# A change to a kernel

A Trainium2 kernel in Tile. Each change is traced through the code before it is run; then its result is given, and at the end why.

## The inputs

From the reference program:

~~~python
D_MODEL = 1024
BATCH = 1
SEQ = 512
DEPTH = 2
N_MIXERS = 2
DA_HEADS = 8
DA_HEAD_DIM = D_MODEL // DA_HEADS // 2
DA_V_DIM = 2 * DA_HEAD_DIM
ROPE_THETA = 10000.0
Q_BLOCK = 128
CONV_WIDTH = 31
D_FF_DENSE = 2816
N_EXPERTS = 8
TOP_K = 2
D_FF_EXPERT = 3584
MOE_BLOCK = 128
EPS = 1e-6
N_EVEN = (DEPTH + 1) // 2
N_ODD = DEPTH // 2
kernel_name = "hybrid_diffattn_conformer_moe_adaln"
_first_inputs = setup_inputs
_narrow_inputs = setup_inputs
~~~

The reference program's inputs, by name, type and shape:

~~~text
x: float32 [1, 512, 1024]
c: float32 [1, 1024]
positions: int32 [1, 512]
w_ada: float32 [2, 1024, 6144]
b_ada: float32 [2, 6144]
norm_mix_g: float32 [2, 1024]
norm_ffn_g: float32 [2, 1024]
attn_w_qkv: float32 [1, 1024, 3072]
attn_w_o: float32 [1, 1024, 1024]
lam_q1: float32 [1, 64]
lam_k1: float32 [1, 64]
lam_q2: float32 [1, 64]
lam_k2: float32 [1, 64]
attn_subln_g: float32 [1, 128]
conv_w_pw1: float32 [1, 1024, 2048]
conv_b_pw1: float32 [1, 2048]
conv_w_dw: float32 [1, 31, 1024]
conv_b_dw: float32 [1, 1024]
conv_ln_g: float32 [1, 1024]
conv_ln_b: float32 [1, 1024]
conv_w_pw2: float32 [1, 1024, 1024]
conv_b_pw2: float32 [1, 1024]
ffn_w_gate: float32 [1, 1024, 2816]
ffn_w_up: float32 [1, 1024, 2816]
ffn_w_down: float32 [1, 2816, 1024]
moe_w_router: float32 [1, 1024, 8]
moe_w_gate: float32 [1, 8, 1024, 3584]
moe_w_up: float32 [1, 8, 1024, 3584]
moe_w_down: float32 [1, 8, 3584, 1024]
final_g: float32 [1024]
~~~

## The kernel

This version passes the check below. Parts that the changes do not touch are left out, as marked.

~~~python
import math
from contextlib import ExitStack
import concourse.bass as bass
import concourse.tile as tile
from concourse import mybir
from concourse.masks import make_identity, make_causal_mask, make_upper_triangular
from concourse._compat import with_exitstack
F32 = mybir.dt.float32
F32R = mybir.dt.float32r
BF16 = mybir.dt.bfloat16
I32 = mybir.dt.int32
U32 = mybir.dt.uint32
AF = mybir.ActivationFunctionType
ALU = mybir.AluOpType
AX = mybir.AxisListType
PSUM = bass.MemoryType.PSUM
P = 128
T = 512
NT = T // P
D = 1024
KD = D // P
NH = 8
FF = 2816
FE = 3584
NE = 8
CW = 31
PAD = CW - 1
EPS = 1e-6
LAMBDA_INIT = 0.8 - 0.6 * math.exp(-0.3 * 0)
OSC = 2.0 ** -20
UC = 2048
PE_TAPS = (6, 6, 6, 13)
POOL_TAPS = (8, 8, 8, 7)
NCH = FE // 256
SIZES = (128, 256, 320, 384, 512)
PASSES = ((128,), (256,), (320,), (256, 128), (256, 256))
R_NM, R_NF, R_ADA, R_PW1, R_DW, R_BDW, R_LNG, R_LNB, R_PW2, R_SUB = 0, 2, 4, 16, 18, 49, 50, 51, 52, 53
@with_exitstack
def body(ctx, tc, x, c, positions, w_ada, b_ada, norm_mix_g, norm_ffn_g, attn_w_qkv, attn_w_o,
         lam_q1, lam_k1, lam_q2, lam_k2, attn_subln_g, conv_w_pw1, conv_b_pw1, conv_w_dw, conv_b_dw,
         conv_ln_g, conv_ln_b, conv_w_pw2, conv_b_pw2, ffn_w_gate, ffn_w_up, ffn_w_down,
         moe_w_router, moe_w_gate, moe_w_up, moe_w_down, final_g, inv_freq, out, dbg=None):
    nc = tc.nc
    V, S, G, PE, SP = nc.vector, nc.scalar, nc.gpsimd, nc.tensor, nc.sync
    dbg = dbg or {}
    def pool(**kw):
        return tc.tile_pool(reuse_waits="tile", **kw)
    def opened(**kw):
        guard = pool(**kw)
        return guard, guard.__enter__()
    def close(*guards):
        for g in guards:
            g.__exit__(None, None, None)
    def mk(pl, shape, dt, tag, **kw):
        return pl.tile(shape, dt, tag=tag, name=tag, **kw)
    def mm(o, a, b, start, stop):
        PE.matmul(o, a, b, start=start, stop=stop)
    def mm3(o, ah, al, bh, bl, start, stop):
        mm(o, ah, bh, start, False)
        mm(o, ah, bl, False, False)
        mm(o, al, bh, False, stop)
    def lo(o, a, h):
        return V.tensor_tensor(o, a, h.bitcast(F32), op=ALU.subtract).ins
    def hilo(h, l, a):
        return S.copy(h, a).ins, lo(l, a, h)
    def stt(o, a, s, b, op0=ALU.mult, op1=ALU.add):
        V.scalar_tensor_tensor(o, a, s, b, op0, op1)
    def bcast(src, n):
        return bass.AP(tensor=src.tensor, offset=src.offset, ap=[[0, P], [1, n]])
    def dump(name, t):
        if name in dbg:
            SP.dma_start(dbg[name].rearrange("(k p) t -> p k t", p=P), t)
    cst = ctx.enter_context(pool(name="cst", bufs=1))
    dram = ctx.enter_context(tc.tile_pool(name="dram", bufs=1, space=bass.MemoryType.DRAM))
    rawA = ctx.enter_context(pool(name="rawA", bufs=1))
# ... lines 76 to 78 left out
    hpg, hp = opened(name="hp", bufs=1, side="right")
    raws = [mk(rawA, [P, UC], F32, f"raw{i}") for i in range(3)]
    wts = [(mk(wpA, [P, UC], F32R, f"wh{i}"), mk(wpA, [P, UC], F32R, f"wl{i}")) for i in range(2)]
    free = list(raws)
    def raw():
        return free.pop(0)
    def done(r):
        if any(r is q for q in raws):
            free.append(r)
    def tmp(dt=F32, n=T):
        return mk(tp, [P, n], dt, "tmp")
    def load_cols(w, c0, n, r=None):
        r = r or raw()
        SP.dma_start(r.rearrange("p (k f) -> p k f", f=n), w[:, c0:c0 + n].rearrange("(k p) f -> p k f", p=P))
        return r
    def load_rows(w, r0):
        r = raw()
        SP.dma_start(r.rearrange("p (j f) -> p j f", j=2), w[r0:r0 + 2 * P, :].rearrange("(j p) f -> p j f", p=P))
        return r
    def split(r, w):
        h, l = w
        hilo(h, l, r)
        done(r)
        return h, l
    ident = mk(cst, [P, P], F32, "ident")
    make_identity(nc, ident)
    onesf = mk(cst, [P, P], F32, "onesf")
    V.memset(onesf, 1.0)
    epst = mk(cst, [P, 1], F32, "epst")
    V.memset(epst, EPS)
    nbi = mk(cst, [P, NE], I32, "nbi")
    idx = mk(cst, [P, 32], I32, "idx")
    gsl = mk(cst, [P, 32], F32, "gsl")
    onesr = mk(cd, [P, P], F32R, "onesr")
    S.copy(onesr, onesf)
    identb = mk(cd, [P, P], BF16, "identb")
    V.tensor_copy(identb, ident)
    cmask = mk(cd, [P, P], BF16, "cmask")
    make_causal_mask(nc, cmask, -1e30)
    vec = mk(cd, [P, KD, 64], F32, "vec")
# ... lines 119 to 123 left out
    def mod(l, s):
        return mods[:, l, s * 8:(s + 1) * 8]
    def ada_load(l, g, h):
        return load_cols(w_ada[l, h * 512:(h + 1) * 512], g * 512, 512)
    def ada_half(acc, h, r):
        for k in range(4):
            w = r[:, k * 512:(k + 1) * 512]
            s = ca[:, h * 4 + k:h * 4 + k + 1]
            if h == 0 and k == 0:
                V.tensor_scalar(acc, w, s, None, ALU.mult)
            else:
                stt(acc, w, s, acc)
        done(r)
    def ada_bias(l, g, m):
        k0 = (g % 2) * 4
        V.tensor_tensor(mods[:, l, g * 4:(g + 1) * 4], m, vec[:, k0:k0 + 4, R_ADA + 6 * l + g // 2], op=ALU.add)
    def ada_end(l, g, acc, b):
        for j in range(4):
            PE.transpose(b[:, j, :], acc[:, j * P:(j + 1) * P], ident)
        m = mods[:, l, g * 4:(g + 1) * 4]
        V.reduce_sum(m, b, axis=AX.X)
        ada_bias(l, g, m)
    def make_a(i, l, s, row, ks=slice(0, KD)):
        stt(amod[:, i, ks], mod(l, s)[:, ks], 1.0, vec[:, ks, row], ALU.add, ALU.mult)
    HALVES = [slice(0, T // 2), slice(T // 2, T)]
    def rsqrt(acc, n, r=None, cs=HALVES):
        r, v, t, HALVES = r or tmp(), tmp(), tmp(), cs
        for c in HALVES:
            at["rsqrt"] = S.activation(r[:, c], acc[c.start * 2 // T][:, c], AF.Abs_reciprocal_sqrt, bias=epst, scale=1.0 / n).ins
        for c in HALVES:
            V.tensor_scalar(v[:, c], acc[c.start * 2 // T][:, c], -0.5 / n, -0.5 * EPS, ALU.mult, ALU.add)
        for c in HALVES:
            V.tensor_tensor(t[:, c], r[:, c], r[:, c], op=ALU.mult)
# ... lines 157 to 162 left out
    def table(func, after):
        S.activation(junk, after[:, 0:1], func, bias=epst, scale=0.0)
    sums = []
    def sq_acc(acc, src, k, n, parts=None, held=0):
        sh, sl, tq = tmp(F32R), tmp(F32R), tmp()
        parts = parts or (HALVES if k == n - 1 else [slice(0, T)])
        for c in parts:
            S.activation(tq[:, c], src[:, c], AF.Square)
            S.copy(sh[:, c], tq[:, c])
            lo(sl[:, c], tq[:, c], sh[:, c])
        if len(sums) > held:
            sq_mm(*sums.pop(0))
        sums.append((acc, sh, sl, k, n, parts))
        if k == n - 1 and not held:
            sq_mm(*sums.pop(0))
    def sq_mm(acc, sh, sl, k, n, parts):
        for a, c in zip(acc, HALVES):
            if any(c.start >= q.start and c.stop <= q.stop for q in parts):
                mm(a[:, c], onesr, sh[:, c], k == 0, False)
                mm(a[:, c], onesr, sl[:, c], False, k == n - 1)
    def modulate(k, t, b, c=slice(0, T)):
        S.activation(hH[:, k, c], t, AF.Identity, bias=b)
        stt(hL[:, k, c], t, b, hH[:, k, c].bitcast(F32), ALU.add, ALU.subtract)
    def norm_mod(k, rstd, ai, l, s, cs=None):
        t = tmp()
        for c in cs or ([slice(0, T)] if k else HALVES):
            stt(t[:, c], xT[:, k, c], amod[:, ai, k:k + 1], rstd[:, c], ALU.mult, ALU.mult)
            modulate(k, t[:, c], mod(l, s)[:, k:k + 1], c)
# ... lines 191 to 193 left out
    def bk(tag, shape=None):
        return mk(psA, shape or [P, 512], F32, tag, bufs={"pj": 3, "sc": 3, "tr": 2}[tag])
# ... lines 196 to 205 left out
    for r0, src in ((R_NM, norm_mix_g), (R_NF, norm_ffn_g), (R_ADA, b_ada.rearrange("l (s d) -> (l s) d", d=D)),
                    (R_PW1, conv_b_pw1.rearrange("o (s d) -> (o s) d", d=D)), (R_DW, conv_w_dw[0]),
                    (R_BDW, conv_b_dw), (R_LNG, conv_ln_g), (R_LNB, conv_ln_b), (R_PW2, conv_b_pw2)):
# ... lines 209 to 217 left out
    def load_early():
        while early and (early[0] in (0, 1, 2) or free):
            n = early.pop(0)
            if n in (0, 1, 2):
                pl, tag = places[n]
                first.append(load_cols(qkv, n * D, 256, mk(pl, [P, UC], F32, tag)))
            else:
                u0.append(ada_load(0, *n))
# ... lines 226 to 232 left out
    MAGIC = 12582912.0
# ... lines 234 to 254 left out
    S.activation(st, st, AF.Sqrt, bias=epst, scale=1.0 / D)
# ... lines 256 to 292 left out
    def first_mod(k0):
        make_a(0, 0, 1, R_NM, slice(k0, k0 + 4))
        for k in range(k0, k0 + 4):
            t = tmp()
            V.tensor_scalar(t, oT[:, k, :], amod[:, 0, k:k + 1], None, ALU.mult)
            modulate(k, t, mod(0, 0)[:, k:k + 1])
    def qk_split(r, w):
        h, l = w
        for s in range(2):
            rv = r.rearrange("p (k h s f) -> p s k h f", k=KD, h=4, s=2)[:, s]
            hs, ls = [w.rearrange("p (k s h f) -> p s k h f", k=KD, h=4, s=2)[:, s] for w in (h, l)]
            hilo(hs, ls, rv)
        done(r)
        return h, l
    def qk_mm(w, banks, s, ks):
        h, l = w
        for k in ks:
            cs = slice(k * 256 + s * P, k * 256 + (s + 1) * P)
            mm3(banks[s], h[:, cs], l[:, cs], hH[:, k, :], hL[:, k, :], k == 0, k == KD - 1)
    def rope_pack(which, banks, store):
        t = [tmp() for _ in range(4)]
        V.tensor_tensor(t[0], banks[0], cosT, op=ALU.mult)
        V.tensor_tensor(t[1], banks[1], sinT, op=ALU.mult)
        V.tensor_tensor(t[2], banks[1], cosT, op=ALU.mult)
        V.tensor_tensor(t[3], banks[0], sinT, op=ALU.mult)
# ... lines 318 to 330 left out
    def v_mm(w, t, ks, b):
        h, l = w
        for k in ks:
            ws, tt = slice(k * 256, (k + 1) * 256), slice(t * P, (t + 1) * P)
            mm3(b, hH[:, k, tt], hL[:, k, tt], h[:, ws], l[:, ws], k == 0, k == KD - 1)
    def new_v():
        return mk(ap, [P, NT, 256], F32R, "vh"), mk(ap, [P, NT, 256], F32R, "vl")
    def v_evac(vv, t, b):
        hilo(vv[0][:, t, :], vv[1][:, t, :], b)
# ... lines 340 to 366 left out
    def tr_step(q, s):
        jp, qb = divmod(s, NT)
        if qb == 0:
            q["a", jp] = mk(ap, [P, NT, T], F32R, "aTh"), mk(ap, [P, NT, T], F32R, "aTl")
        b = bk("tr", [P, NT, P])
        for kb in range(qb + 1):
            PE.transpose(b[:, kb, :], q["p", s][:, kb * P:(kb + 1) * P], ident)
        qs = slice(qb * P, (qb + 1) * P)
        hilo(*(a[:, 0:qb + 1, qs] for a in q["a", jp]), b[:, 0:qb + 1, :])
    def av_step(q, i, jp):
        aTh, aTl = q["a", jp]
        vh, vl = q["v"]
        b = bk("tr")
        for kb in range(NT):
            vs, qs = slice(jp * P, (jp + 1) * P), slice(kb * P, T)
            mm3(b[:, qs], vh[:, kb, vs], vl[:, kb, vs], aTh[:, kb, qs], aTl[:, kb, qs], kb == 0, kb == NT - 1)
        S.mul(oT[:, 2 * i + jp, :], b, OSC)
    def subln(i):
        big = float(2.0 ** 128 * OSC * OSC)
        ss = bk("tr", [P, 2, NT])
# ... lines 387 to 393 left out
        S.activation(r, v, AF.Abs_reciprocal_sqrt, scale=1.0 / P)
        V.tensor_tensor(w, r, r, op=ALU.mult)
# ... lines 396 to 405 left out
    def o_split(n):
        hilo(hH[:, n, :], hL[:, n, :], oT[:, n, :])
    def att_steps(q, i):
        def grp(*fs):
            return lambda: [f() for f in fs]
        sc = [lambda s=s: sc_step(q, s) for s in range(8)]
        tr = [lambda s=s: tr_step(q, s) for s in range(8)]
        av = [lambda jp=jp: av_step(q, i, jp) for jp in range(2)]
        return [sc[0], sc[1], grp(sc[2], tr[0]), grp(sc[3], tr[1]), grp(sc[4], tr[2]), grp(sc[5], tr[3]),
                grp(sc[6], av[0], tr[4]), grp(sc[7], tr[5]), tr[6], grp(tr[7], av[1]), lambda: subln(i)]
# ... lines 416 to 450 left out
    at = {"load": 0, "use": 0}
    ada_pend, ada_box = [], {}
    def add_w(load, slot, qk=False):
        u = dict(load=load, slot=slot, qk=qk)
        stream.append(u)
        units.append(u)
    def add_ada(n):
        for _ in range(n):
            if ada_list:
                l, g, h = ada_list.pop(0)
                stream.append(dict(load=lambda l=l, g=g, h=h: ada_load(l, g, h), ada=(l, g, h)))
    def fill():
        while at["load"] < len(stream) and free:
            u = stream[at["load"]]
            u["raw"] = u["load"]()
            at["load"] += 1
    def ada_flush():
        while ada_pend:
            l, g, acc = ada_pend.pop(0)
            ada_end(l, g, acc, ada_bank([P, 4, P]))
            if l == 1 and g >= 10:
                gs = slice((g - 10) * 512, (g - 9) * 512)
                b2 = ada_bank()
                mm(b2, onesf, acc, True, False)
                mm(b2, onesf[0:1, :], brow[0:1, gs], False, True)
                S.copy(gfb[:, gs], b2)
# ... lines 477 to 491 left out
    def advance(n):
        ada_flush()
        while at["use"] < len(stream) and (n > len(units) or "w" not in units[n - 1]):
            take()
    def take_ada():
        if "ada" in stream[at["use"]]:
            take()
# ... lines 499 to 503 left out
    U_WO = len(units)
# ... lines 505 to 508 left out
    U_FF = len(units)
    def add_ff(load):
        add_w(load, (U_FF - len(units)) % 4)
        add_ada(1)
    ff_steps = []
    for j in range(FF // 256):
        for w, kind in ((ffn_w_gate, "g"), (ffn_w_up, "u")):
# ... lines 516 to 529 left out
    def ada_bank(shape=None):
        return bk("tr", shape)
# ... lines 532 to 544 left out
    for i in range(1, 4):
        att = att_steps(state[i - 1], i - 1)
        box = {}
        U = 3 * (i - 1)
        def qk_slice(which, s, ks):
            if s == 0 and ks[0] == 0:
                box[which, "b"] = [bk("pj"), bk("pj")]
                advance(U + which + 2)
            qk_mm(units[U + which]["w"], box[which, "b"], s, ks)
            if s == 1 and ks[-1] == KD - 1:
                rope_pack(which, box[which, "b"], state[i])
        def v_slice(t, ks):
            if ks[0] == 0:
                box["bv"] = bk("pj")[:, 0:256]
            v_mm(units[U + 2]["w"], t, ks, box["bv"])
            if ks[-1] == KD - 1:
                if t == 0:
                    state[i]["v"] = new_v()
                v_evac(state[i]["v"], t, box["bv"])
# ... lines 564 to 576 left out
        for f in att[done_att:]:
            f()
    def col_mm(i, f, b, ks, c=slice(0, T)):
        h, l = units[i]["w"]
        for k in ks:
            cs = slice(k * 256 + f * P, k * 256 + (f + 1) * P)
            mm3(b[:, c], h[:, cs], l[:, cs], hH[:, k, c], hL[:, k, c], k == 0, k == KD - 1)
# ... lines 584 to 589 left out
    def x_tile(t):
        xn = mk(ap, [P, D], F32, ("qp", "uh", "ul", "qp")[t])
        S.dma_start(xn, x[0, t * P:(t + 1) * P, :])
        for h in range(2):
            b = bk("sc", [P, 4, P])
            for k in range(4):
                PE.transpose(b[:, k, :], xn[:, (4 * h + k) * P:(4 * h + k + 1) * P], ident)
            S.copy(xT[:, 4 * h:4 * h + 4, t * P:(t + 1) * P], b)
# ... lines 598 to 617 left out
    more = [mk(rawB, [P, UC], F32, f"raw{i}") for i in (3, 4)]
    raws += more
    free += more
    gfb = mk(rawB, [P, D], F32, "gfb")
# ... lines 622 to 634 left out
    ada_bank = lambda shape=None: bk("sc", shape)
    def evac_wo(f, b, c=slice(0, T), held=0):
        stt(xT[:, f, c], b[:, c], mod(0, 2)[:, f:f + 1], xT[:, f, c])
        sq_acc(acc, xT[:, f, :], f, KD, [c], held)
# ... lines 639 to 655 left out
    def bank(shape=None):
        turn[0] += 1
        return bk(("pj", "pj", "sc", "sc", "sc", "pj", "tr", "tr")[(turn[0] - 1) % 8], shape)
    def gate_up(n, c, ks=range(KD)):
        for k in ks:
            for f in range(2):
                col_mm(U_FF + n, f, first[n][f], [k], c)
# ... lines 663 to 675 left out
    for n, (kind, j) in enumerate(ff_steps):
# ... lines 677 to 679 left out
        if kind in "gu":
# ... lines 681 to 723 left out
    def cbank(tag="b"):
        return mk(psC, [P, 512], F32, tag)
# ... lines 726 to 733 left out
    def sigmoid(j, f, b):
        sg = tmp()
        S.activation(sg, b, AF.Sigmoid, bias=vec[:, 2 * j + f, R_PW1 + 1:R_PW1 + 2])
        pairs[j, "g", f] = sg
    def pw1(j, which):
        i = U_PW1 + 2 * j + which
        advance(min(i + 2, U_PW2))
        pairs[j, which] = [cbank(), cbank()]
        for k in range(KD):
            for f in range(2):
                col_mm(i, f, pairs[j, which][f], [k])
        if which == 0:
            for f in range(2):
                sigmoid(j, f, pairs[j, 0][f])
    def pw1_first():
        for which in range(2):
            pairs[0, which] = [cbank(), cbank()]
        for f in range(2):
            for k in range(KD):
                for which in range(2):
                    col_mm(U_PW1 + which, f, pairs[0, which][f], [k])
            sigmoid(0, f, pairs[0, 0][f])
    def gate_pair(j):
        u = [mk(cp, [P, T + PAD], F32, "u%d" % f, bufs=2) for f in range(2)]
        uh = [mk(cp, [P, T + PAD], F32R, "cuh%d" % f) for f in range(2)]
        ul = [mk(cp, [P, T + PAD], F32R, "cul%d" % f) for f in range(2)]
        for f in range(2):
            fi = 2 * j + f
            G.memset(u[f][:, 0:PAD], 0.0)
            stt(u[f][:, PAD:], pairs[j, 1][f], vec[:, fi, R_PW1:R_PW1 + 1], pairs.pop((j, "g", f)), ALU.add, ALU.mult)
            hilo(uh[f], ul[f], u[f])
        pairs[j] = u, uh, ul
    def tap(j, f, t):
        return vec[:, 2 * j + f, R_DW + t:R_DW + t + 1]
    def diag(j, t, f):
        dh, dl = mk(cp, [P, P], F32R, "dh", bufs=8), mk(cp, [P, P], F32R, "dl", bufs=8)
        for o, w in ((dh, dwh), (dl, dwl)):
            S.mul(o, ident, w[:, 2 * j + f, t:t + 1].bitcast(F32))
        return dh, dl
    def pool_tap(j, t, f):
        u, fi = pairs[j][0], 2 * j + f
        if t == PE_TAPS[j]:
            S.activation(xc[:, fi, :], u[f][:, t:t + T], AF.Identity, bias=vec[:, fi, R_BDW:R_BDW + 1], scale=tap(j, f, t))
            return
        pr = tmp()
        S.mul(pr, u[f][:, t:t + T], tap(j, f, t))
        G.tensor_tensor(xc[:, fi, :], xc[:, fi, :], pr, op=ALU.add)
    def conv_sums(j):
        for f in (2 * j, 2 * j + 1):
            sq = tmp()
            S.activation(sq, xc[:, f, :], AF.Square)
            mm(s1, onesf, xc[:, f, :], f == 0, f == KD - 1)
            mm(s2, onesf, sq, f == 0, f == KD - 1)
# ... lines 787 to 792 left out
        def dve_tap(t, f):
            ut = u[f][:, t:t + T]
            if t == n_pe + n_pool:
                V.tensor_scalar(vb[f], ut, tap(j, f, t), None, ALU.mult)
            else:
                stt(vb[f], ut, tap(j, f, t), vb[f])
# ... lines 799 to 801 left out
        def step(q, k):
            for _ in range(k):
                if q:
                    (pool_tap if q is pl else dve_tap)(*((j,) + q.pop(0) if q is pl else q.pop(0)))
# ... lines 806 to 857 left out
    for c in HALVES:
        stt(ex[:, c], s2[:, c], 1.0 / D, ex[:, c], ALU.mult, ALU.subtract)
    rstd = rsqrt([ex, ex], 1)
    table(AF.Silu, rstd)
    stt(shift, s1, 1.0 / D, rstd, ALU.mult, ALU.mult)
    def ln_out(k):
        t = tmp()
        V.tensor_tensor(t, xc[:, k, :], rstd, op=ALU.mult)
        V.tensor_tensor(t, t, shift, op=ALU.subtract)
        S.activation(t, t, AF.Silu, bias=vec[:, k, R_LNB:R_LNB + 1], scale=vec[:, k, R_LNG:R_LNG + 1])
        hilo(hH[:, k, :], hL[:, k, :], t)
    bg2 = mk(cd, [P, KD], F32, "bg2")
    V.tensor_tensor(bg2, mod(1, 2), vec[:, :, R_PW2], op=ALU.mult)
    acc = None
    def evac_pw2(f, b):
        t = tmp()
        S.activation(t, b, AF.Identity, bias=bg2[:, f:f + 1], scale=mod(1, 2)[:, f:f + 1])
        V.tensor_tensor(xT[:, f, :], xT[:, f, :], t, op=ALU.add)
        sq_acc(acc, xT[:, f, :], f, KD)
    bs = [cbank("b") for _ in range(2)] + [cbank("cv") for _ in range(2)]
# ... lines 878 to 895 left out
    rawC = ctx.enter_context(pool(name="rawC", bufs=1))
    raws.append(mk(rawC, [P, UC], F32, "raw5"))
    NQ = FE // 512
    order = [("g", 0), ("u", 0)]
    for q in range(NQ):
        order += [(kind, q + 1) for kind in "gu"] * (q + 1 < NQ) + [("d", q)]
    order = [(kind, q, h) for kind, q in order for h in range(2)]
    NU = len(order)
    R0, R = len(raws), len(raws) + 5
    HALVES_D = [slice(0, D // 2), slice(D // 2, D)]
    gu_src = {"g": moe_w_gate[0], "u": moe_w_up[0]}
    cur = [0, 1, 0, 0]
    def unit(n):
        e, passes = cur[0:2]
        if e <= n // NU < e + passes:
            return e
        return n // NU if passes == 1 else None
    def at_end(n):
        return n == NE * NU - 1 and cur[0:2] == [NE - 1, 1]
    def load_unit(n, queue=SP):
        e = unit(n)
        r = raws[n % R]
        if e == NE and n == NE * NU:
            queue.dma_start(r[:, 0:D], bcast(final_g, D))
        if e is None or e >= NE:
            return
        kind, q, h = order[n % NU]
        if kind == "d":
            v, r0 = moe_w_down[0, e], q * 512 + h * 256
            r, v = r.rearrange("p (j f) -> p j f", j=2), v[r0:r0 + 256, :].rearrange("(j p) f -> p j f", p=P)
            cur[2] += 1
            for c in HALVES_D if at_end(n) else [slice(0, D)]:
                queue.dma_start(r[:, :, c], v[:, :, c])
        else:
            cur[2] += 1
            v = gu_src[kind][e, h * 512:(h + 1) * 512, q * 512:(q + 1) * 512]
            queue.dma_start(r.rearrange("p (k f) -> p k f", k=4), v.rearrange("(k p) f -> p k f", p=P))
    def split_unit(n, parts=1):
        e = unit(n)
        if e is None or e >= NE:
            return
        last = at_end(n)
        form = "p (j h f) -> p h j f" if last else "p (h j f) -> p h j f"
        parts = 2 if last else parts
        ts = [t.rearrange(form, h=parts, j=2) for t in (*wts[n % 4], raws[n % R])]
        for c in range(parts):
            hilo(*[t[:, c] for t in ts])
        load_unit(n + R)
    for n in range(R0):
        load_unit(n)
    rpg, rp = opened(name="rp", bufs=1, side="right")
    psg, psR = opened(name="psR", bufs=8, space=PSUM)
    def bank(shape=None):
        return mk(psR, shape or [P, 512], F32, "b")
    hdr = mk(dram, [T + P, D], F32, "hdr")
    xdr = mk(dram, [T + P, D], F32, "xdr")
    zero = mk(rp, [P, D], F32, "zero")
    G.memset(zero, 0.0)
    for d in (hdr, xdr):
        S.dma_start(d[T:T + P, :], zero)
    wr = mk(rp, [P, KD, NE], F32, "wr")
    wrh, wrl = mk(rp, [P, KD, NE], F32R, "wrh"), mk(rp, [P, KD, NE], F32R, "wrl")
    S.dma_start(wr, moe_w_router[0].rearrange("(k p) e -> p k e", p=P))
    hilo(wrh, wrl, wr)
    onesb = mk(rp, [P, P], BF16, "onesb")
    G.memset(onesb, 1.0)
    trib = mk(rp, [P, P], BF16, "trib")
    make_upper_triangular(nc, trib, 1.0, diag=False)
    iota = mk(rp, [P, P], F32, "iota")
    G.iota(iota, pattern=[[1, P]], base=0, channel_multiplier=0, allow_small_or_imprecise_dtypes=True)
    tile0 = mk(rp, [P, 2 * NT], F32, "tile0")
    G.iota(tile0.rearrange("p (t c) -> p t c", c=2), pattern=[[P, NT], [0, 2]], base=-T, channel_multiplier=0,
           allow_small_or_imprecise_dtypes=True)
    part = mk(rp, [P, 1], F32, "part")
    G.iota(part, pattern=[[0, 1]], base=0, channel_multiplier=1, allow_small_or_imprecise_dtypes=True)
    dummy = mk(rp, [P, 1], F32, "dummy")
    G.iota(dummy, pattern=[[0, 1]], base=T, channel_multiplier=1, allow_small_or_imprecise_dtypes=True)
    def by_token(nat, k, src, dst, act):
        b = bank([P, NT, P])
        for j in range(NT):
            PE.transpose(b[:, j, :], src[:, j * P:(j + 1) * P], ident)
        (S.copy if act else V.tensor_copy)(nat[:, :, k * P:(k + 1) * P], b)
        if k % 4 == 3:
            c = slice((k - 3) * P, (k + 1) * P)
            for j in range(NT):
                SP.dma_start(dst[j * P:(j + 1) * P, c], nat[:, j, c])
    with tc.issue_after(at["rsqrt"]):
        table(AF.Exp, epst)
    nat = mk(rp, [P, NT, D], F32, "nat")
    for k in range(KD):
        by_token(nat, k, xT[:, k, :], xdr, True)
    lgp = bank()
    hn = mk(rp, [P, KD, T], F32, "hn")
    for k in range(KD):
        u = hn[:, k, :]
        stt(u, xT[:, k, :], amod[:, 3, k:k + 1], rstd, ALU.mult, ALU.mult)
    for n, k in enumerate(range(KD)):
        u, sh = hn[:, k, :], mod(1, 3)[:, k:k + 1]
        S.activation(hH[:, k, :], u, AF.Identity, bias=sh)
        stt(hL[:, k, :], u, sh, hH[:, k, :].bitcast(F32), ALU.add, ALU.subtract)
        mm3(lgp[0:NE, :], wrh[:, k, :], wrl[:, k, :], hH[:, k, :], hL[:, k, :], n == 0, n == KD - 1)
    lgT = mk(rp, [NE, T], F32, "lgT")
    V.tensor_copy(lgT, lgp[0:NE, :])
    b = bank([P, NT, NE])
    for t in range(NT):
        PE.transpose(b[:, t, :], lgT[:, t * P:(t + 1) * P], ident[0:NE, 0:NE])
    lg = mk(rp, [P, NT, NE], F32, "lg")
    V.tensor_copy(lg, b)
    if "lg" in dbg:
        SP.dma_start(dbg["lg"].rearrange("(t p) e -> p t e", p=P), lg)
    top, topi = mk(rp, [P, NT, 8], F32, "top"), mk(rp, [P, NT, 8], U32, "topi")
    for t in range(NT):
        V.max(top[:, t, :], lg[:, t, :])
    for t in range(NT):
        V.max_index(topi[:, t, :], top[:, t, :], lg[:, t, :])
    ef = mk(rp, [P, NT, 2], F32, "ef")
    V.tensor_copy(ef, topi[:, :, 0:2])
    NA = 2 * NT
    oh = mk(rp, [P, NT, 2, NE], F32, "oh")
    V.tensor_tensor(oh.rearrange("p t c e -> p (t c) e"), iota[:, None, 0:NE].to_broadcast([P, NA, NE]),
                    ef.rearrange("p t c -> p (t c)").unsqueeze(2).to_broadcast([P, NA, NE]), op=ALU.is_equal)
    ohs = mk(rp, [P, NT, NE], BF16, "ohs")
    V.tensor_tensor(ohs, oh[:, :, 0, :], oh[:, :, 1, :], op=ALU.add)
    gt = mk(rp, [P, NT, 2], F32, "gt")
    V.tensor_tensor(gt[:, :, 1], top[:, :, 1], top[:, :, 0], op=ALU.subtract)
    S.activation(gt[:, :, 1], gt[:, :, 1], AF.Exp)
    nat = mk(rp, [P, NT, D], F32, "nat")
    for k in range(KD):
        u = hn[:, k, :]
        if k in (0, 1, 2, 3):
            G.tensor_tensor(u, u, mod(1, 3)[:, k:k + 1].to_broadcast([P, T]), op=ALU.add)
        else:
            S.activation(u, u, AF.Identity, bias=mod(1, 3)[:, k:k + 1])
        by_token(nat, k, u, hdr, True)
    rk = bank([P, NT + 1, NE])
    for t in range(NT + 1):
        for u in range(min(t, NT - 1) + 1):
            mm(rk[:, t, :], trib if u == t else onesb, ohs[:, u, :], u == 0, u == min(t, NT - 1))
    V.tensor_scalar(gt[:, :, 0], gt[:, :, 1], 1.0, None, ALU.add)
    V.reciprocal(gt[:, :, 0], gt[:, :, 0])
    V.tensor_tensor(gt[:, :, 1], gt[:, :, 1], gt[:, :, 0], op=ALU.mult)
    pr = mk(rp, [P, NT, 2, NE], F32, "pr")
    V.tensor_tensor(pr, oh, rk[:, 0:NT, None, :].to_broadcast([P, NT, 2, NE]), op=ALU.mult)
    slot = mk(rp, [P, NA], F32, "slot")
    V.reduce_sum(slot, pr.rearrange("p t c e -> p (t c) e"), axis=AX.X)
    blk = mk(rp, [P, NA], F32, "blk")
    V.tensor_scalar(blk, slot, float(P) - 0.5, None, ALU.is_gt)
    for q in range(2, NT):
        stt(blk, slot, float(q * P) - 0.5, blk, ALU.is_gt, ALU.add)
    row, col = mk(rp, [P, NA], F32, "row"), mk(rp, [P, NA], F32, "col")
    stt(row, blk, -float(P), slot)
    stt(col, ef.rearrange("p t c -> p (t c)"), 4.0, blk)
    oh1, oh1f = mk(rp, [P, NA, P], BF16, "oh1"), mk(rp, [P, NA, P], F32, "oh1f")
    oh2 = mk(rp, [P, NA, 32], F32, "oh2")
    val = mk(rp, [P, NA], F32, "val")
    sel = mk(rp, [P, NA, 2, 32], BF16, "sel")
    selg = mk(rp, [P, NA, 32], F32, "selg")
    by_row = lambda v, n: v.unsqueeze(2).to_broadcast([P, NA, n])
    V.tensor_tensor(oh1, iota[:, None, :].to_broadcast([P, NA, P]), by_row(row, P), op=ALU.is_equal)
    V.tensor_tensor(oh2, iota[:, None, 0:32].to_broadcast([P, NA, 32]), by_row(col, 32), op=ALU.is_equal)
    V.tensor_scalar(val, row, part, -1.0, ALU.subtract, ALU.mult)
    V.tensor_tensor(sel[:, :, 0, :], oh2, by_row(val, 32), op=ALU.mult)
    V.tensor_tensor(sel[:, :, 1, :], oh2, by_row(tile0, 32), op=ALU.mult)
    ib = bank([P, 32])
    for a in range(NA):
        for q in range(2):
            mm(ib, oh1[:, a, :], sel[:, a, q, :], a == q == 0, a == NA - 1 and q == 1)
    V.tensor_scalar(idx, ib, dummy, None, ALU.add)
    S.copy(oh1f, oh1)
    V.tensor_tensor(selg, oh2, by_row(gt.rearrange("p t c -> p (t c)"), 32), op=ALU.mult)
    gb = bank([P, 32])
    for a in range(NA):
        mm(gb, oh1f[:, a, :], selg[:, a], a == 0, a == NA - 1)
    V.tensor_copy(gsl, gb)
    arm = mk(rp, [P, NE], F32, "arm")
    V.tensor_scalar(arm, rk[:, NT, :], 0.0, None, ALU.is_gt)
    for n in SIZES[:-1]:
        stt(arm, rk[:, NT, :], float(n), arm, ALU.is_gt, ALU.add)
    V.tensor_copy(nbi, arm)
    for n in range(2):
        split_unit(n, 4)
    close(psg, rpg, xpg, hpg, cdg, tpg)
    mo = ctx.enter_context(pool(name="mo", bufs=1))
    pm = ctx.enter_context(pool(name="pm", bufs=1, space=PSUM))
    wts[2:] = [(mk(mo, [P, UC], F32R, f"wh{n}"), mk(mo, [P, UC], F32R, f"wl{n}")) for n in (2, 3)]
    raws += [mk(mo, [P, UC], F32, f"raw{n}") for n in range(len(raws), R)]
    NX = max(n for ns in PASSES for n in ns)
    xh, xl = mk(mo, [P, KD, NX], F32R, "xh"), mk(mo, [P, KD, NX], F32R, "xl")
    pad = {q: mk(mo, [1, 1], F32, "pad%d" % n) for n, q in enumerate((SP, G))}
    big = mk(mo, [P, KD * NX], F32, "big")
    def bank(shape=None, tag="b", n=6):
        return mk(pm, shape or [P, 512], F32, tag, bufs=n)
    def cols(side, b, w):
        return slice(NX - b * P - w, NX - b * P) if side else slice(b * P, b * P + w)
    def gather(e, b, xb=None):
        xb = mk(mo, [P, D], F32, "nat") if xb is None else xb
        cur[3] += 1
        G.indirect_dma_start(out=xb, out_offset=None, in_=hdr,
                             in_offset=bass.IndirectOffsetOnAxis(ap=idx[:, e * 4 + b:e * 4 + b + 1], axis=0))
        return xb
    def later(j):
        return big[:, (j - 1) * D:j * D]
    def line_up(queue, n):
        for _ in range(n % 8):
            queue.dma_start(pad[queue], final_g[0:1].rearrange("(a b) -> a b", a=1))
    def gather_more(e):
        line_up(G, 1 - cur[3])
        rp = nc.values_load(nbi[0:1, e:e + 1], engines=[mybir.EngineType.Pool], min_val=0, max_val=len(PASSES))
        with tc.If(rp > 1):
            for b in (1, 2):
                gather(e, b, later(b))
    def place(side, b, w, xb):
        for h in range(2):
            pt = bank([P, 4, P])
            hs = slice(4 * h, 4 * h + 4)
            for k in range(4):
                PE.transpose(pt[:, k, 0:w], xb[0:w, (4 * h + k) * P:(4 * h + k + 1) * P], ident[0:w, 0:w])
            done = hilo(xh[:, hs, cols(side, b, w)], xl[:, hs, cols(side, b, w)], pt[:, :, 0:w])
        return done
    def scatter(e, b, w, halves, y):
        for n, o in enumerate(halves):
            hs = slice(n * 512, (n + 1) * 512)
            stt(y[0:w, hs], o[0:w], gsl[0:w, e * 4 + b:e * 4 + b + 1], gfb[0:w, hs], ALU.mult, ALU.mult)
        cur[3] += 1
        G.indirect_dma_start(out=xdr, out_offset=bass.IndirectOffsetOnAxis(ap=idx[0:w, e * 4 + b:e * 4 + b + 1], axis=0),
                             in_=y[0:w], in_offset=None, compute_op=ALU.add)
        if e == NE - 1:
            table(AF.Sqrt, y)
    def start(e):
        line_up(SP, NU - 2 * (e == 1) - R - 2 - cur[2])
        for i in range(R):
            load_unit(e * NU + i)
        for i in range(2):
            split_unit(e * NU + i)
    def skip_expert(e):
        cur[:] = e, 1, 0, 0
        if e + 1 < NE:
            xb = gather(e + 1, 0)
            gather_more(e + 1)
            start(e + 1)
            place((e + 1) % 2, 0, P, xb)
        else:
            start(NE)
            table(AF.Sqrt, gsl)
    def next_split(n, behind=()):
        if n >= 2:
            with ExitStack() as order_kept:
                for ins in behind:
                    order_kept.enter_context(tc.issue_after(ins))
                split_unit(n + 2)
    def hidden(n):
        m = 4 * NX // n
        h = mk(mo, [P, m, n], F32R, "hid", bufs=2)
        return [h[:, i, :] for i in range(m)]
    def hidden_sums(n):
        m = 2 * NX // n
        h = mk(mo, [P, m, n], F32, "sg", bufs=2)
        return [h[:, i, :] for i in range(m)]
    def small_pass(e, b0, side, u0, after):
# ... lines 1155 to 1157 left out
        def transposed(q):
            pt = bank([P, 4, P])
            for j in range(4):
                PE.transpose(pt[:, j, :], h[q][:, j * P:(j + 1) * P], ident)
            hid[q] = hidden(T)[0:2]
            behind["S"], behind["V"] = hilo(*hid[q], pt.rearrange("p j t -> p (j t)"))
        for i, (kind, q, hf) in enumerate(order):
            next_split(u0 + i, behind.values())
            wh, wl = wts[(u0 + i) % 4]
            if kind == "d":
                for n in range(2):
                    for j in range(2):
# ... lines 1170 to 1188 left out
                behind["V"] = V.tensor_tensor(h[q], h[q], b["u"], op=ALU.mult).ins
# ... lines 1190 to 1193 left out
    def large_pass(e, b0, N, side, u0, after):
# ... lines 1195 to 1198 left out
        def hid_split(q, f):
            for _ in range(2):
                if not room:
                    room.extend(hidden(N))
                hid.setdefault((q, f), []).append(room.pop(0))
            hilo(*hid[q, f], sg.pop(f))
# ... lines 1205 to 1208 left out
        for i, (kind, q, hf) in enumerate(order):
# ... lines 1210 to 1249 left out
            for f in range(4):
# ... lines 1251 to 1255 left out
                else:
                    V.tensor_tensor(sg[f], sg[f], o, op=ALU.mult)
                    if q == 0:
                        hid_split(0, f)
            if kind == "u" and after and q == NQ - 2:
                xb = gather(*after[0:2])
        halves = {}
        for n, w in blocks:
# ... lines 1264 to 1269 left out
        for n, w in blocks:
            y = later(n) if n else mk(mo, [P, D], F32, "nat")
            scatter(e, b0 + n, w, [halves[n, h] for h in range(2)], y)
        if after:
            after[3]()
    def expert(e, sizes):
        cur[:] = e, len(sizes), 0, 0
        table(AF.Silu, epst)
        b0 = 0
        for p, N in enumerate(sizes):
            side, u0 = (e + p) % 2, (e + p) * NU
            b1 = b0 - -N // P
            after = None
            if p + 1 < len(sizes):
                after = e, b1, 1 - side, (lambda: gather(e, b1 + 1, later(1))) if sizes[p + 1] > P else (lambda: None)
            elif e + 1 < NE:
                after = e + 1, 0, (e + 1) % 2, lambda: gather_more(e + 1)
            if N > P:
                large_pass(e, b0, N, side, u0, after)
            else:
                small_pass(e, b0, side, u0, after)
            b0 = b1
        cur[1] = 1
        if len(sizes) > 1:
            start(e + 1)
    for n in (2, 3):
        split_unit(n)
    xb = gather(0, 0)
    for b in (1, 2):
        gather(0, b, later(b))
    for n in range(R0, R):
        load_unit(n, G)
    place(0, 0, P, xb)
    fgb = raws[NE * NU % R][:, 0:D]
    for e in range(NE):
        rv = nc.values_load(nbi[0:1, e:e + 1], min_val=0, max_val=len(PASSES))
        for i in tc.Switch(rv, len(PASSES) + 1):
            if i == 0:
                skip_expert(e)
            else:
                expert(e, PASSES[i - 1])
    for t in range(NT):
        xf = mk(mo, [P, D], F32, ("wh2", "wl2", "wh3", "wl3")[t])
        (SP, S)[t % 2].dma_start(xf, xdr[t * P:(t + 1) * P, :])
        ss = mk(mo, [P, 1], F32, "ss", bufs=NT)
        S.activation(mk(mo, [P, D], F32, "xh"), xf, AF.Square, accum_out=ss)
        S.activation(ss, ss, AF.Sqrt, bias=epst, scale=1.0 / D)
        V.reciprocal(ss, ss)
        stt(xf, xf, ss, fgb, ALU.mult, ALU.mult)
        (SP, S)[t % 2].dma_start(out[0, t * P:(t + 1) * P, :], xf)
_INS = ['x', 'c', 'positions', 'w_ada', 'b_ada', 'norm_mix_g', 'norm_ffn_g', 'attn_w_qkv', 'attn_w_o',
        'lam_q1', 'lam_k1', 'lam_q2', 'lam_k2', 'attn_subln_g', 'conv_w_pw1', 'conv_b_pw1', 'conv_w_dw',
        'conv_b_dw', 'conv_ln_g', 'conv_ln_b', 'conv_w_pw2', 'conv_b_pw2', 'ffn_w_gate', 'ffn_w_up',
        'ffn_w_down', 'moe_w_router', 'moe_w_gate', 'moe_w_up', 'moe_w_down', 'final_g']
def kernel(**inputs):
    import numpy as np
    import concourse.bacc as bacc
    from concourse.bass_utils import run_bass_kernel_spmd
    nc = bacc.Bacc("TRN2", target_bir_lowering=False, num_devices=1)
    half = np.arange(32, dtype=np.float32) / np.float32(32)
    freq = np.float32(10000.0) ** (-half)
    arrays, args = {}, []
    named = [(n, np.ascontiguousarray(inputs[n])) for n in _INS]
    named.append(("inv_freq", np.ascontiguousarray(np.tile(freq.astype(np.float32), 4)[:, None])))
    for name, a in named:
        arrays[f"in_{name}_dram"] = a
        args.append(nc.dram_tensor(f"in_{name}_dram", a.shape, mybir.dt.from_np(a.dtype), kind="ExternalInput").ap())
    out = nc.dram_tensor("out_0_dram", (1, T, D), F32, kind="ExternalOutput").ap()
    with tile.TileContext(nc) as tc:
        body(tc, *args, out)
    r = run_bass_kernel_spmd(nc, [arrays], core_ids=[0])
    return r.results[0]["out_0_dram"]
~~~

## The check

Each version is built for the chip and then run in the instruction-level simulator with its race detector on. The run must end, and the outputs must be finite and agree with the reference within bounds. A version can fail by a data race, a semaphore race, a deadlock, NaN or inf, wrong values, a read of memory that it has not written, or a refusal by the build. The simulator fills memory that was never written with NaN and refuses most reads of bytes that still belong to an earlier tile. Tile gives a tile its slot at its first write; tiles of one tag take their slots in the order in which the code first writes them, while other ready work may be reordered; a deadlock over slots is found when the kernel is built. The race detector takes semaphore waits and drains, with what follows from them, as order. Queue order serves between TensorE's matmuls and transposes, except in the row-tile case below; on another engine it does not order a compute instruction's write after an earlier compute instruction's read, whatever the distance. It also counts as data races, when nothing orders them, two engines on one PSUM bank and 32-partition quadrant, reads included; two matmuls from different row tiles of one tiling mode into one bank and quadrant; and two Pool instructions in which different Q7 cores both read or both write the same 16 partitions, the cores being counted from each operand's start partition. A wait on an engine's compute instruction covers its earlier compute instructions. Most reads of SBUF or PSUM bytes last written under another tensor's name are refused, padding included.

## Change 1, to the kernel above

~~~diff
--- before.py
+++ after.py
@@ -34,6 +34,8 @@
 NCH = FE // 256
 SIZES = (128, 256, 320, 384, 512)
 PASSES = ((128,), (256,), (320,), (256, 128), (256, 256))
+HOLDS = (320, 256, 128, 128, 128, 128, 128, 128)
+TURN = (0, 2, 3, 4, 1, 5, 6, 7)
 R_NM, R_NF, R_ADA, R_PW1, R_DW, R_BDW, R_LNG, R_LNB, R_PW2, R_SUB = 0, 2, 4, 16, 18, 49, 50, 51, 52, 53
 @with_exitstack
 def body(ctx, tc, x, c, positions, w_ada, b_ada, norm_mix_g, norm_ffn_g, attn_w_qkv, attn_w_o,
@@ -106,7 +108,8 @@
     V.memset(onesf, 1.0)
     epst = mk(cst, [P, 1], F32, "epst")
     V.memset(epst, EPS)
-    nbi = mk(cst, [P, NE], I32, "nbi")
+    nbi = mk(cst, [P, NE + 1], I32, "nbi")
+    prm = mk(cst, [P, NE], U32, "prm")
     idx = mk(cst, [P, 32], I32, "idx")
     gsl = mk(cst, [P, 32], F32, "gsl")
     onesr = mk(cd, [P, P], F32R, "onesr")
@@ -905,6 +908,7 @@
     HALVES_D = [slice(0, D // 2), slice(D // 2, D)]
     gu_src = {"g": moe_w_gate[0], "u": moe_w_up[0]}
     cur = [0, 1, 0, 0]
+    ids = {}
     def unit(n):
         e, passes = cur[0:2]
         if e <= n // NU < e + passes:
@@ -921,15 +925,16 @@
             return
         kind, q, h = order[n % NU]
         if kind == "d":
-            v, r0 = moe_w_down[0, e], q * 512 + h * 256
-            r, v = r.rearrange("p (j f) -> p j f", j=2), v[r0:r0 + 256, :].rearrange("(j p) f -> p j f", p=P)
+            r0 = q * 512 + h * 256
+            v = moe_w_down[0, bass.ds(ids[e], 1), r0:r0 + 256, :]
+            r, v = r.rearrange("p (j f) -> p j f", j=2), v.rearrange("o (j p) f -> p (o j) f", p=P)
             cur[2] += 1
             for c in HALVES_D if at_end(n) else [slice(0, D)]:
                 queue.dma_start(r[:, :, c], v[:, :, c])
         else:
             cur[2] += 1
-            v = gu_src[kind][e, h * 512:(h + 1) * 512, q * 512:(q + 1) * 512]
-            queue.dma_start(r.rearrange("p (k f) -> p k f", k=4), v.rearrange("(k p) f -> p k f", p=P))
+            v = gu_src[kind][bass.ds(ids[e], 1), h * 512:(h + 1) * 512, q * 512:(q + 1) * 512]
+            queue.dma_start(r.rearrange("p (k f) -> p k f", k=4), v.rearrange("o (k p) f -> p (o k) f", p=P))
     def split_unit(n, parts=1):
         e = unit(n)
         if e is None or e >= NE:
@@ -941,8 +946,6 @@
         for c in range(parts):
             hilo(*[t[:, c] for t in ts])
         load_unit(n + R)
-    for n in range(R0):
-        load_unit(n)
     rpg, rp = opened(name="rp", bufs=1, side="right")
     psg, psR = opened(name="psR", bufs=8, space=PSUM)
     def bank(shape=None):
@@ -968,6 +971,11 @@
            allow_small_or_imprecise_dtypes=True)
     part = mk(rp, [P, 1], F32, "part")
     G.iota(part, pattern=[[0, 1]], base=0, channel_multiplier=1, allow_small_or_imprecise_dtypes=True)
+    mine = mk(rp, [P, NE], F32, "mine")
+    G.iota(mine, pattern=[[-1, NE]], base=0, channel_multiplier=0, allow_small_or_imprecise_dtypes=True)
+    holds = mk(rp, [P, NE], F32, "holds")
+    for e, n in enumerate(HOLDS):
+        G.memset(holds[:, e:e + 1], float(8 * n))
     dummy = mk(rp, [P, 1], F32, "dummy")
     G.iota(dummy, pattern=[[0, 1]], base=T, channel_multiplier=1, allow_small_or_imprecise_dtypes=True)
     def by_token(nat, k, src, dst, act):
@@ -1008,12 +1016,12 @@
         V.max(top[:, t, :], lg[:, t, :])
     for t in range(NT):
         V.max_index(topi[:, t, :], top[:, t, :], lg[:, t, :])
-    ef = mk(rp, [P, NT, 2], F32, "ef")
-    V.tensor_copy(ef, topi[:, :, 0:2])
+    te = mk(rp, [P, NT, 2], F32, "te")
+    V.tensor_copy(te, topi[:, :, 0:2])
     NA = 2 * NT
     oh = mk(rp, [P, NT, 2, NE], F32, "oh")
     V.tensor_tensor(oh.rearrange("p t c e -> p (t c) e"), iota[:, None, 0:NE].to_broadcast([P, NA, NE]),
-                    ef.rearrange("p t c -> p (t c)").unsqueeze(2).to_broadcast([P, NA, NE]), op=ALU.is_equal)
+                    te.rearrange("p t c -> p (t c)").unsqueeze(2).to_broadcast([P, NA, NE]), op=ALU.is_equal)
     ohs = mk(rp, [P, NT, NE], BF16, "ohs")
     V.tensor_tensor(ohs, oh[:, :, 0, :], oh[:, :, 1, :], op=ALU.add)
     gt = mk(rp, [P, NT, 2], F32, "gt")
@@ -1031,6 +1039,22 @@
     for t in range(NT + 1):
         for u in range(min(t, NT - 1) + 1):
             mm(rk[:, t, :], trib if u == t else onesb, ohs[:, u, :], u == 0, u == min(t, NT - 1))
+    keys, srt = mk(rp, [P, NE], F32, "keys"), mk(rp, [P, NE], F32, "srt")
+    stt(keys, rk[:, NT, :], 8.0, mine)
+    V.max(srt, keys)
+    V.max_index(prm, srt, keys)
+    for s, r in enumerate(TURN):
+        ids[s] = nc.values_load(prm[0:1, r:r + 1], engines=[mybir.EngineType.SP], min_val=0, max_val=NE - 1)
+    for n in range(R0):
+        load_unit(n)
+    more, rank = mk(rp, [P, NE, NE], F32, "more"), mk(rp, [P, NE], F32, "rank")
+    V.tensor_tensor(more, keys[:, None, :].to_broadcast([P, NE, NE]), keys.unsqueeze(2).to_broadcast([P, NE, NE]),
+                    op=ALU.is_gt)
+    V.reduce_sum(rank, more, axis=AX.X)
+    er, ef = mk(rp, [P, NT, 2, NE], F32, "er"), mk(rp, [P, NT, 2], F32, "ef")
+    V.tensor_tensor(er.rearrange("p t c e -> p (t c) e"), oh.rearrange("p t c e -> p (t c) e"),
+                    rank[:, None, :].to_broadcast([P, NA, NE]), op=ALU.mult)
+    V.reduce_sum(ef.rearrange("p t c -> p (t c)"), er.rearrange("p t c e -> p (t c) e"), axis=AX.X)
     V.tensor_scalar(gt[:, :, 0], gt[:, :, 1], 1.0, None, ALU.add)
     V.reciprocal(gt[:, :, 0], gt[:, :, 0])
     V.tensor_tensor(gt[:, :, 1], gt[:, :, 1], gt[:, :, 0], op=ALU.mult)
@@ -1067,10 +1091,12 @@
     for a in range(NA):
         mm(gb, oh1f[:, a, :], selg[:, a], a == 0, a == NA - 1)
     V.tensor_copy(gsl, gb)
-    arm = mk(rp, [P, NE], F32, "arm")
-    V.tensor_scalar(arm, rk[:, NT, :], 0.0, None, ALU.is_gt)
+    arm, over = mk(rp, [P, NE + 1], F32, "arm"), mk(rp, [P, NE], F32, "over")
+    V.tensor_tensor(over, srt, holds, op=ALU.is_gt)
+    V.reduce_sum(arm[:, NE:NE + 1], over, axis=AX.X)
+    V.tensor_scalar(arm[:, 0:NE], srt, 0.0, None, ALU.is_gt)
     for n in SIZES[:-1]:
-        stt(arm, rk[:, NT, :], float(n), arm, ALU.is_gt, ALU.add)
+        stt(arm[:, 0:NE], srt, float(8 * n), arm[:, 0:NE], ALU.is_gt, ALU.add)
     V.tensor_copy(nbi, arm)
     for n in range(2):
         split_unit(n, 4)
@@ -1087,11 +1113,13 @@
         return mk(pm, shape or [P, 512], F32, tag, bufs=n)
     def cols(side, b, w):
         return slice(NX - b * P - w, NX - b * P) if side else slice(b * P, b * P + w)
+    def at(e, b):
+        return slice(TURN[e] * 4 + b, TURN[e] * 4 + b + 1)
     def gather(e, b, xb=None):
         xb = mk(mo, [P, D], F32, "nat") if xb is None else xb
         cur[3] += 1
         G.indirect_dma_start(out=xb, out_offset=None, in_=hdr,
-                             in_offset=bass.IndirectOffsetOnAxis(ap=idx[:, e * 4 + b:e * 4 + b + 1], axis=0))
+                             in_offset=bass.IndirectOffsetOnAxis(ap=idx[:, at(e, b)], axis=0))
         return xb
     def later(j):
         return big[:, (j - 1) * D:j * D]
@@ -1099,8 +1127,12 @@
         for _ in range(n % 8):
             queue.dma_start(pad[queue], final_g[0:1].rearrange("(a b) -> a b", a=1))
     def gather_more(e):
+        if straight:
+            for b in range(1, -(-HOLDS[TURN[e]] // P)):
+                gather(e, b, later(b))
+            return
         line_up(G, 1 - cur[3])
-        rp = nc.values_load(nbi[0:1, e:e + 1], engines=[mybir.EngineType.Pool], min_val=0, max_val=len(PASSES))
+        rp = nc.values_load(nbi[0:1, TURN[e]:TURN[e] + 1], engines=[mybir.EngineType.Pool], min_val=0, max_val=len(PASSES))
         with tc.If(rp > 1):
             for b in (1, 2):
                 gather(e, b, later(b))
@@ -1115,9 +1147,9 @@
     def scatter(e, b, w, halves, y):
         for n, o in enumerate(halves):
             hs = slice(n * 512, (n + 1) * 512)
-            stt(y[0:w, hs], o[0:w], gsl[0:w, e * 4 + b:e * 4 + b + 1], gfb[0:w, hs], ALU.mult, ALU.mult)
+            stt(y[0:w, hs], o[0:w], gsl[0:w, at(e, b)], gfb[0:w, hs], ALU.mult, ALU.mult)
         cur[3] += 1
-        G.indirect_dma_start(out=xdr, out_offset=bass.IndirectOffsetOnAxis(ap=idx[0:w, e * 4 + b:e * 4 + b + 1], axis=0),
+        G.indirect_dma_start(out=xdr, out_offset=bass.IndirectOffsetOnAxis(ap=idx[0:w, at(e, b)], axis=0),
                              in_=y[0:w], in_offset=None, compute_op=ALU.add)
         if e == NE - 1:
             table(AF.Sqrt, y)
@@ -1298,25 +1330,37 @@
     for b in (1, 2):
         gather(0, b, later(b))
     for n in range(R0, R):
-        load_unit(n, G)
+        load_unit(n)
     place(0, 0, P, xb)
     fgb = raws[NE * NU % R][:, 0:D]
-    for e in range(NE):
-        rv = nc.values_load(nbi[0:1, e:e + 1], min_val=0, max_val=len(PASSES))
-        for i in tc.Switch(rv, len(PASSES) + 1):
-            if i == 0:
-                skip_expert(e)
-            else:
-                expert(e, PASSES[i - 1])
-    for t in range(NT):
-        xf = mk(mo, [P, D], F32, ("wh2", "wl2", "wh3", "wl3")[t])
-        (SP, S)[t % 2].dma_start(xf, xdr[t * P:(t + 1) * P, :])
-        ss = mk(mo, [P, 1], F32, "ss", bufs=NT)
-        S.activation(mk(mo, [P, D], F32, "xh"), xf, AF.Square, accum_out=ss)
-        S.activation(ss, ss, AF.Sqrt, bias=epst, scale=1.0 / D)
-        V.reciprocal(ss, ss)
-        stt(xf, xf, ss, fgb, ALU.mult, ALU.mult)
-        (SP, S)[t % 2].dma_start(out[0, t * P:(t + 1) * P, :], xf)
+    def last_norm():
+        for t in range(NT):
+            xf = mk(mo, [P, D], F32, ("wh2", "wl2", "wh3", "wl3")[t])
+            (SP, S)[t % 2].dma_start(xf, xdr[t * P:(t + 1) * P, :])
+            ss = mk(mo, [P, 1], F32, "ss", bufs=NT)
+            S.activation(mk(mo, [P, D], F32, "xh"), xf, AF.Square, accum_out=ss)
+            S.activation(ss, ss, AF.Sqrt, bias=epst, scale=1.0 / D)
+            V.reciprocal(ss, ss)
+            stt(xf, xf, ss, fgb, ALU.mult, ALU.mult)
+            (SP, S)[t % 2].dma_start(out[0, t * P:(t + 1) * P, :], xf)
+    fits = nc.values_load(nbi[0:1, NE:NE + 1], min_val=0, max_val=NE)
+    straight = False
+    before = list(cur)
+    with tc.If(fits > 0) as cmp:
+        for e in range(NE):
+            rv = nc.values_load(nbi[0:1, TURN[e]:TURN[e] + 1], min_val=0, max_val=len(PASSES))
+            for i in tc.Switch(rv, len(PASSES) + 1):
+                if i == 0:
+                    skip_expert(e)
+                else:
+                    expert(e, PASSES[i - 1])
+        last_norm()
+    with cmp.Else():
+        straight = True
+        cur[:] = before
+        for e in range(NE):
+            expert(e, (HOLDS[TURN[e]],))
+        last_norm()
 _INS = ['x', 'c', 'positions', 'w_ada', 'b_ada', 'norm_mix_g', 'norm_ffn_g', 'attn_w_qkv', 'attn_w_o',
         'lam_q1', 'lam_k1', 'lam_q2', 'lam_k2', 'attn_subln_g', 'conv_w_pw1', 'conv_b_pw1', 'conv_w_dw',
         'conv_b_dw', 'conv_ln_g', 'conv_ln_b', 'conv_w_pw2', 'conv_b_pw2', 'ffn_w_gate', 'ffn_w_up',
~~~

### Trace

1. The hunks.
- `HOLDS` (slot capacity per rank) and `TURN` (turn to rank) are new constants.
- `nbi` grows to `[P, 9]`; `prm` `[P, 8]` U32 is new, in `cst`.
- `ids` is a new dict; `load_unit` takes the expert from `bass.ds(ids[e], 1)`.
- The first `R0` calls of `load_unit` move below the routing.
- `mine` (iota) and `holds` (eight memsets) are new Pool-written tiles in `rp`.
- The old `ef` becomes `te`.
- New `keys`, `srt`, `prm`, eight `values_load` on SP, `more`, `rank`, `er`, and `ef` as rank.
- `arm` grows to 9 columns; `over` is new.
- A new `def at(e, b)` indexes `idx` and `gsl`.
- `gather_more` gains a `straight` branch; `scatter` uses `at`.
- Loads `R0..R-1` move from queue `G` to SP.
- The expert loop and `last_norm` are traced in both arms of `tc.If(fits > 0)`.

2. Name clash on `at`. The dict `at = {"load": 0, "use": 0}` is used by `rsqrt`, `fill`, `advance`, `take_ada` and `tc.issue_after(at["rsqrt"])`. Does any of these run after `def at` rebinds the local? All printed uses come before the routing; `last_norm` uses `AF.Sqrt` and `V.reciprocal`, not `rsqrt`. The lines left out of `small_pass` and `large_pass` cannot be checked. The new tile `more` rebinds a list already consumed by `raws += more` and `free += more`.

3. Keys. `stt(keys, rk[:, NT, :], 8.0, mine)` gives 8·count − e, with `mine` = 0, −1, …, −7 from `pattern=[[-1, NE]]`. It has one PSUM input and one SBUF input on VectorE, which is legal. Two keys are equal only if 8(c1 − c2) = e1 − e2, and |e1 − e2| ≤ 7, so all keys differ. `V.max` puts the largest first, as `top[:, :, 0]` is used, so `prm[r]` is the expert of rank r. `more[p, i, j] = keys[j] > keys[i]`, summed over j, is the rank of expert i, the inverse of `prm`. `ef` = Σ `oh`·`rank` is the rank of the chosen expert, so `col` = 4·rank + blk lies in 0..31.

4. Thresholds. Is 8c − e > 8n the same as c > n? For c = n + 1 the key is at least 8n + 1, so the test is true. For c = n the key is at most 8n, so it is false. With n = 0, an empty expert 0 has key 0 and `is_gt 0.0` is false. `over` compares `srt[r]` with 8·`HOLDS[r]`, both by rank, and `arm[:, 8]` is 0..8, inside `max_val=NE`. All nine columns of `arm` are written before `V.tensor_copy(nbi, arm)`.

5. Turn against rank. `TURN` is a permutation of 0..7. Turn 1 uses weights `ids[1] = prm[2]`, columns `at(1, b)` = 8 + b, count `nbi[2]`, capacity `HOLDS[2]` = 128. Turn 4 uses `prm[1]`, columns 4 + b, capacity 256. Turn 7 uses `prm[7]`, columns 28 + b. Weights, slots and arm all name the same rank.

6. Queues. `ids` are loaded with `engines=[SP]` only. Every call is now `load_unit(n)`, `load_unit(n + R)` or `load_unit(e * NU + i)` with default `queue=SP`, and the `G` argument is dropped, so no other engine needs the register. The form `"o (k p) f -> p (o k) f"` has o = 1 and yields `[128, 4, 512]`, matching `r`; the down form yields `[128, 2, 1024]`. Eight ids are live on SP at the start of the expert section, beside `fits`; the Trainium skill does not say how many registers a sequencer has. This remains a build risk.

7. Moved loads. `R0` = 6 and `R` = 11, `NU` = 2·(2 + 6·3 + 1) = 42. Units 0..5 are now loaded after `ids` is filled and before `split_unit(n, 4)` for n = 0, 1, which reads `raws[0]`, `raws[1]`. At that point `len(raws)` is 6 and `load_unit(11)`, `load_unit(12)` address `raws[0]`, `raws[1]`. Every raw is written before its split, and Tile supplies the waits.

8. Which arm runs. The counts sum to 1024 and `HOLDS` sums to 1344. The `Else` arm needs rank 2 at or below 128. With a near-even router (mean 128) the third largest is usually above 128 and the `If` arm runs; with a skewed router the `Else` arm runs. The inputs decide, so both are traced.

9. `Else` arm. The `If` arm ends with `cur` = [7, 1, …] and `cur[:] = before` restores it; `expert` resets it anyway. Turn 0 is `large_pass` with N = 320: block 0 is placed, blocks 1 and 2 sit in `later(1)`, `later(2)` from the gathers ahead of the `If`. Its `after[3]` is `gather_more(1)` with `range(1, 1)`, empty. In turn 3, `gather_more(4)` runs `range(1, 2)` and fills `later(1)` from column 5. Turn 4 (N = 256, side 0) needs only that block; `later(1)` was last read by turn 0's scatter, a dependency inside one traced block. Turns 5..7 are `small_pass`. At turn 7 `at_end(335)` holds, and `load_unit(336)` fills `raws[336 % 11 = 6]`, which is `fgb`. An empty expert is not skipped: its `ib` column is 0, `idx` = `dummy` = T + p, unique rows zeroed in `hdr`, with `gsl` 0, so it adds zero. Whether the hidden part of `large_pass` touches `later(2)` for N = 256 is left out; if it did, those bytes were written earlier under `big`.

10. `If` arm. `straight = False` is bound before the first `gather_more` is traced. The arm is the old loop with `TURN` indices, now with `Switch` and the inner `tc.If(rp > 1)` nested one level deeper. `line_up` pads DMA counts modulo 8: `start` issues `(NU - 2 * (e == 1) - R - 2 - cur[2]) % 8` pad DMAs. Those counts are taken inside each arm from `cur` reset at entry, so the five loads moved from `G` to SP before the `If` shift every arm alike. The two outer arms issue different DMA counts, but only the kernel end follows them.

11. Slots across arms. `last_norm` takes tags `wh2`, `wl2`, `wh3`, `wl3`, `xh` with `bufs=1`, whose first tiles are allocated outside the `If`. In the `If` arm `xf` needs the slot of `wts[2][0]` released, yet the later-traced `Else` arm still writes and reads `wts[2]`, `wts[3]`, `xh`. A release depends on all accessors, and some of them now lie in the other arm. At run time the arms exclude each other, so no real conflict exists. A slot allocator that walks the arms in trace order would find `xf` waiting on a release behind the `Else` arm, a deadlock at build. How releases are placed across arms is not settled here. The question stays open.

12. Space. New tiles in `rp` are under 1 KiB per partition; no PSUM tile is added.

13. Weighing. The routing arithmetic, indices and load order close on printed lines in steps 3 to 10. No fault is certain on the printed code. The possible faults rank as follows: first the tag reuse across arms in step 11 (deadlock at build), then register pressure in step 6 (refusal). The riskiest new data access is the weight load through `ids[e]`, closed by `V.max_index(prm, srt, keys)` preceding the `values_load` and by every load running on SP. The forecast is a pass, with low confidence because of step 11.

Verdict before the run: it passes the check (chance of passing: 47 in 100).

### Result

The version deadlocked.

~~~text
DeadlockException: Deadlock detected!
Tile wl2_122053 (needed by I-122054, InstDMACopy from kernel.py::1339) is waiting for a slot of tag 'wl2' (without tag= or offset=, a tile's tag is its name) of pool 'mo' (bufs=1); all of that tag's slots are held by wl2_8050.
Tile wl3_122071 (needed by I-122072, InstDMACopy from kernel.py::1339) is waiting for a slot of tag 'wl3' (without tag= or offset=, a tile's tag is its name) of pool 'mo' (bufs=1); all of that tag's slots are held by wl3_8052.
Tile wh2_122044 (needed by I-122045, InstDMACopy from kernel.py::1339) is waiting for a slot of tag 'wh2' (without tag= or offset=, a tile's tag is its name) of pool 'mo' (bufs=1); all of that tag's slots are held by wh2_8049.
Tile wh3_122062 (needed by I-122063, InstDMACopy from kernel.py::1339) is waiting for a slot of tag 'wh3' (without tag= or offset=, a tile's tag is its name) of pool 'mo' (bufs=1); all of that tag's slots are held by wh3_8051.
If the tiles on a line above must be live at the same time, raise bufs= for their tag or give some of them another tag.
  line 1382, in kernel: with tile.TileContext(nc) as tc:
~~~

## Trying a fix

Step 11 found this: `last_norm` in the first arm asks for `wh2`, `wl2`, `wh3`, `wl3` (wh2_122044 to wl3_122071), whose only slots wh2_8049 to wl3_8052 hold `wts[2]`, `wts[3]`, still needed by the `Else` arm. One call after both arms frees them.

~~~diff
--- before.py
+++ after.py
@@ -1355,5 +1355,4 @@
                 else:
                     expert(e, PASSES[i - 1])
-        last_norm()
     with cmp.Else():
         straight = True
@@ -1361,5 +1360,5 @@
         for e in range(NE):
             expert(e, (HOLDS[TURN[e]],))
-        last_norm()
+    last_norm()
 _INS = ['x', 'c', 'positions', 'w_ada', 'b_ada', 'norm_mix_g', 'norm_ffn_g', 'attn_w_qkv', 'attn_w_o',
         'lam_q1', 'lam_k1', 'lam_q2', 'lam_k2', 'attn_subln_g', 'conv_w_pw1', 'conv_b_pw1', 'conv_w_dw',
~~~

After the `Else` arm no code uses `wts[2]`, `wts[3]` or `xh`, so their releases precede the tiles of `last_norm`, as in the passing kernel. Both arms fill `fgb` through unit 336 and scatter into `xdr` before it. No tile or space is added. The remaining risks are the eight `ids` registers, the waits where two arms with unequal DMA counts join, and a fault in the straight arm that the deadlock hid. Chance of passing: 73 in 100.

The patched version passed the check.

The run confirms that one `last_norm()` call behind both arms frees the four slots, so the patch cures the fault for the check; the patched version was not run on a chip. It gives up the norm inside each arm, and with it any interleaving with the last expert there. The result does not show which outer arm ran. The message does not name an arm; the waiting tiles are likely those of the first arm's `last_norm`. That every pass splits its units and scatters, on which the remark about `fgb` and `xdr` rests, is in part on left-out lines of `small_pass` and `large_pass`.

## Why change 1 failed

The rule is Tile's: a release depends on all accessors of the tile, and an `If` with its `Else` is scheduled as one unit. That the arms exclude each other at run time frees nothing, because slots are assigned when the kernel is built. Before the change the loop of the final norm stood after every `Switch`, behind the last accessor. The `xh` tile in `last_norm` is likely the same hazard, though unreported.

On a chip. The build stops while the instructions are being ordered, so no program exists and nothing reaches a chip.

The trace in hindsight. Step 11 reached the cause: "`xf` waiting on a release behind the `Else` arm, a deadlock at build". It then ended with "The question stays open", leaning on "At run time the arms exclude each other". Step 13 ranked this fault first and still wrote "No fault is certain on the printed code". The unchecked assumption was that slots follow the run-time path. The printed code was enough: `bufs=1` on `mo`, `wts[2:]` allocated and split before `tc.If(fits > 0)`, new tiles of those tags in the `If` arm, and `expert` reaching `wts` again in `cmp.Else()` through `split_unit`. The forecast should have been a deadlock at build.

The register risk of step 6 did not come about: the patched version keeps all eight `ids` and passed.

One side remark says too much: step 8 has the `Else` arm run "with a skewed router", but a skew that gives one expert more than 320 tokens, the second more than 256 or the third more than 128 still takes the `If` arm. This does not bear on the failure. The recounts hold: the new `rp` tiles of step 12 take about 740 bytes per partition, under 1 KiB, and 42, 1344 and 6 are right.

To carry over. When code that takes a new tile of a tag whose slots are all held is moved into an arm of `tc.If`/`Else`, check whether the holding tiles are written before the branch and still accessed inside it, in either arm; if so, expect a slot deadlock at build, even where the arms exclude each other at run time.
